# A change to a kernel

A Trainium2 kernel in Tile. Each change is traced through the code before it is run; then its result is given, and at the end why.

## The inputs

From the reference program:

~~~python
D_MODEL = 1024
BATCH = 1
SEQ = 256
DEPTH = 1
N_META = 16
D_MIX = 2 * D_MODEL
SSD_HEAD_DIM = 64
SSD_HEADS = 24
D_SSD = SSD_HEADS * SSD_HEAD_DIM
SSD_GROUPS = 4
SSD_STATE = 128
SSD_CONV = 4
SSD_CHUNK = 128
D_XBC = D_SSD + 2 * SSD_GROUPS * SSD_STATE
D_SC = D_MIX - D_SSD
SC_CONV = 3
D_IN = D_SSD + D_XBC + SSD_HEADS + 3 * D_SC
PEER_HEADS = 8
PEER_KEYS = 128
PEER_EXPERTS = PEER_KEYS * PEER_KEYS
PEER_TOPK = 16
PEER_QDIM = 256
PEER_HALF = PEER_QDIM // 2
PEER_BLOCK = 512
EPS = 1e-6
DEPTH_2 = 2
N_A_LAYERS = DEPTH_2 // 2
N_B_LAYERS = DEPTH_2 - N_A_LAYERS
HG_EXPAND = 128
HG_HEADS = D_MODEL // HG_EXPAND
HG_DV = D_MODEL // HG_HEADS
HG_CHUNK = 32
ATT_HEAD_DIM = 64
ATT_Q_HEADS = D_MODEL // ATT_HEAD_DIM
ATT_KV_HEADS = 2
ATT_GROUP = ATT_Q_HEADS // ATT_KV_HEADS
WINDOW = 128
D_FF = 2816
CONV_WIDTH = 3
F32 = jnp.float32
_drawn_inputs = setup_inputs
def setup_inputs(seed=0):
    out = dict(first_inputs(seed))
    for name, value in second_inputs(seed + 1).items():
        if name != "x":
            out[name + "_2"] = value
    return out
def setup_inputs(seed=0):
    import zlib
    import numpy as np
    out = dict(_drawn_inputs(seed))
    spreads = {}
    factors = {'hg_norm_2': 3.036,
     'hg_lb_logits_2': 7.027,
     'hg_out_norm_2': 5.064,
     'kv_norm_2': 8.0,
     'attn_norm_2': 8.0,
     'attn_sinks_2': 83.793,
     'ffn_norm_2': 2.838,
     'ffn_conv_b_2': 4.368,
     'final_norm_2': 22.842}
    for name, (base, spread) in spreads.items():
        noise = np.random.default_rng([zlib.crc32(name.encode()), seed]).standard_normal(out[name].shape)
        drawn = base * np.exp(spread * noise) if base else spread * noise
        out[name] = __import__('jax').numpy.asarray(drawn.astype(out[name].dtype))
    for name, factor in factors.items():
        out[name] = (out[name] * factor).astype(out[name].dtype)
    return out
~~~

## The kernel

This version passes the check below. Parts that the changes do not touch are left out, as marked.

~~~python
import numpy as np
from contextlib import ExitStack
import concourse.bass as bass
import concourse.tile as tile
from concourse import mybir
import concourse._compat as _compat
def _quiet(msg, *args, **kwargs):
    pass
_compat.warn_once_per_call_stack = _quiet
_compat.log.warn_once_per_call_stack = _quiet
try:
    bass.log.warn_once_per_call_stack = _quiet
except Exception:
    pass
F = mybir.dt.float32
FR = mybir.dt.float32r
# ... lines 17 to 19 left out
OP = mybir.AluOpType
# ... lines 21 to 25 left out
_C = {}
def _consts():
    cols, off = [], 0
    def put(name, arr):
# ... lines 30 to 32 left out
        cols.append(arr)
# ... lines 34 to 39 left out
    put("tri", i[:, None] <= i[None, :])
    put("ugt", i[:, None] > i[None, :])
    second = off
    lev = [np.eye(128)]
    for l in range(7):
        s = 1 << l
        same = (i[:, None] // (2 * s)) == (i[None, :] // (2 * s))
        lev.append(same & ((i[:, None] // s) % 2 == 0) & ((i[None, :] // s) % 2 == 1))
# ... lines 48 to 59 left out
_po = 0
for _n, _w in (("ssd_norm", 12), ("hg_out_norm", 1),
               ("conv_w", 80), ("conv_b", 20), ("sc_w", 12), ("fw0", 66), ("fw1", 66),
               ("fb0", 22), ("fb1", 22), ("lb", 16)):
    _P[_n] = (_po, _w)
    _po += _w
# ... lines 66 to 71 stand in the diff
        return [(0, 0), (0, 1), (1, 0), (0, 2), (0, 3)]
    return [(0, i) for i in range(nq)] + [(1, i) for i in range(nq - 3)]
def layout(inp):
    g = {k: np.asarray(v) for k, v in inp.items()}
    def A(w, c0):
        w = w[:, c0:c0 + 128]
# ... lines 78 to 86 left out
    for what in MIX:
        if what == "d":
            ch.append(A(wdt, 0))
        elif what == "Z":
            ch += zc[zi:zi + 4]
            zi += 4
        elif what == "S":
# ... lines 94 to 113 left out
    for base in (2048, 3072):
        for n in range(2):
            for q in range(4):
                ch.append(Bc(w, base + n * 512, q))
# ... lines 118 to 120 left out
    for l in range(2):
        w = g["ffn_w_up_2"][l]
        ch = []
        for i in range(NFF):
            ch.append(A(w, i * 128))
            ch.append(A(w, 2816 + i * 128))
# ... lines 127 to 165 left out
GAINS = ("g_mix", "g_ffn", "g_final", "hg_norm", "ffn_norm0", "kv_norm", "attn_norm", "ffn_norm1",
         "final_norm")
def build(tc, a, out):
    nc = tc.nc
    top = ExitStack()
    with top:
        const = top.enter_context(tc.tile_pool(name="const", bufs=1))
        wsp = top.enter_context(tc.tile_pool(name="wsp", bufs=3))
# ... lines 174 to 178 left out
        areap = top.enter_context(tc.tile_pool(name="areap", bufs=1, reuse_waits="tile"))
# ... lines 180 to 194 left out
        class Pool:
            def __init__(self, lo, hi, bufs=1):
                self.off, self.hi, self.bufs, self.tags = int(lo * 1024), int(hi * 1024), bufs, {}
            def tile(self, shape, dtype, name=None, tag=None, bufs=None):
                bufs = bufs or self.bufs
                t = self.tags.get(tag or name)
                if t is None:
                    n = 4
                    for d in shape[1:]:
                        n *= d
                    n = (n + 31) // 32 * 32
                    t = self.tags[tag or name] = [[], 0, shape, dtype]
                    for _ in range(bufs):
                        t[0].append(place(self.off, shape, dtype, name))
                        self.off += n
                    assert self.off <= self.hi, (name, self.off, self.hi)
                slots, i, sh, dt_ = t
                assert sh[1:] == shape[1:] and dt_ == dtype, name
                t[1] = i + 1
                x = slots[i % len(slots)]
                return x[:shape[0]] if shape[0] < 128 else x
        V, S, PE, SP = nc.vector, nc.scalar, nc.tensor, nc.sync
        st = {"n": 0, "dma": 0, "split": 0, "done": 0}
        def link(engine, ins):
            if st.get("chain"):
# ... lines 220 to 224 left out
        def mm(o, l, r, start, stop_):
            st["mm"] = PE.matmul(o, l, r, start=start, stop=stop_)
            link("PE", st["mm"])
        def trp(o, x, idn):
            link("PE", PE.transpose(o, x, idn))
        def bank(tag):
            return ps.tile([128, 512], F, name=tag, tag=tag, bufs=4 if tag == "acc" else 2)
        def tied(ins):
            if st.get("tie"):
                tc.add_manual_dep(ins.ins, st["mm"].ins.name, mybir.DependencyInfo(
                    mybir.DependencyClass.NoSync, mybir.DependencyReason.SCHED_ONLY), reason="order")
            return ins
        def tt(o, x, y, op):
            link("V", tied(V.tensor_tensor(out=o, in0=x, in1=y, op=op)))
        def ts(o, x, s1, s2, op0, op1=None):
            if op1 is None:
# ... lines 241 to 245 left out
        def act(o, i, f, **kw):
            link("S", S.activation(o, i, f, **kw))
        def bcast_rows(ap, off, n):
            return bass.AP(tensor=ap.tensor, offset=ap.offset + off, ap=[[0, 128], [1, n]])
        def load_gain(pool, name):
            t = pool.tile([128, 1024], F, name="gain_" + name, bufs=1)
            SP.dma_start(t, bcast_rows(a["gains"], GAINS.index(name) * 1024, 1024))
            return t
        hr = Pool(56, 64)
        hres = hr.tile([128, 2, 1024], F, name="hres")
        xpp = Pool(0, 32, 2)
# ... lines 257 to 263 left out
        SP.dma_start(hres[:, 0], a["x"][:128])
        nc.gpsimd.memset(grow, 0.0)
        SP.dma_start(grow[:1], a["gains"][:1])
        SP.dma_start(cst[:, :128], a["cst"][:, :128])
# ... lines 268 to 275 left out
        def R(n):
            o_, w_ = _R[n]
            return rows[:, o_:o_ + w_]
        ident, iota = C("ident"), C("iota")
        xTh = const.tile([128, 8, 272], FR, name="xTh")
        xTl = const.tile([128, 8, 272], FR, name="xTl")
# ... lines 282 to 288 stand in the diff
        RAW, SA, HB = 4, 2, 3
# ... lines 290 to 299 stand in the diff
        def split_parts():
# ... lines 301 to 313 stand in the diff
                pump_dma()
            return (lambda: act(h, r, AF.Copy)), low
        def pump():
            while st["split"] < min(len(srcs), st["n"] + SA + 1):
                pump_split()
        def wnext():
            pump()
            return take()
        def take():
            n = st["n"]
            st["n"] += 1
            return hs.pop(n), ls.pop(n)
        posts, sides = [], []
        def post(lag, fn):
            posts.append((st["done"] + lag, fn))
        def run_posts(force=False):
            while True:
                due = [p for p in posts if force or p[0] <= st["done"]]
# ... lines 332 to 336 left out
        def add_side(gen, rate=1.0):
            sides.append([gen, rate, 0.0])
        def step_sides():
            for s in list(sides):
                s[2] += s[1]
                while s[2] > 0.0:
# ... lines 343 to 347 left out
                    s[2] -= 1.0 if c is None else c
        def tick():
            st["done"] += 1
            run_posts()
            step_sides()
        def drain():
            run_posts(True)
            while sides:
                step_sides()
                run_posts(True)
# ... lines 358 to 360 left out
        def mm_a(o, hl, rh, rl, c0, n):
            h, l = (x.rearrange("p (k c) -> p k c", k=8) for x in hl)
# ... lines 363 to 370 left out
        def mm_b(o, hl, xh, xl, k0, sl, first, last, nk=2):
            h, l = (x.rearrange("p (k c) -> p k c", k=nk) for x in hl)
            for j in range(nk):
                mm(o, xh[:, k0 + j, sl], h[:, j], first and j == 0, False)
                mm(o, xh[:, k0 + j, sl], l[:, j], False, False)
                mm(o, xl[:, k0 + j, sl], h[:, j], False, last and j == nk - 1)
        def wb(outs, xh, xl, k0, c0, first, last, gap=None):
            hl = wnext()
            for t in range(2):
                mm_b(outs[t], hl, xh, xl, k0, slice(c0 + t * 128, c0 + t * 128 + 128), first, last)
                if gap is not None:
                    gap()
            tick()
        def rstd_of(ssq, n, width, np_=128, eps=EPS, half=None):
# ... lines 385 to 388 left out
            if half is None:
# ... lines 390 to 393 left out
            for _ in range(3):
                if n <= 2:
                    for c in range(n):
                        c = slice(c, c + 1)
# ... lines 398 to 407 left out
        def tr_half(z, n, h, l, c0, np_=128, later=False):
            p = bank("tr").rearrange("p (k t) -> p k t", k=4)[:, :, :np_]
# ... lines 410 to 412 left out
            act(hh, p, AF.Copy)
            low = lambda: tt(l[:, 4 * n:4 * n + 4, c0:c0 + np_], p, hh.bitcast(F), OP.subtract)
# ... lines 415 to 417 left out
        def mm_ak(o, hl, rh, rl, c0, n, ks):
            h, l = (x.rearrange("p (k c) -> p k c", k=8) for x in hl)
# ... lines 420 to 424 left out
        def start_next(h, l, c0, nh, between):
# ... lines 426 to 433 left out
            st["done"] += nh
            return outs
        def scale_of(s2, r):
            rb = rbp.tile([128, 256], F, name="rb")
            if s2 is not None:
                V.tensor_copy(r, rstd_of(s2, 2, 1024))
            p = bank("sm")
# ... lines 441 to 444 left out
            act(rb, p[:, :256], AF.Copy)
            return rb
        def out_phase(pool, xh, xl, c0, ks, res, sets, nh, rs=None, gap=None):
# ... lines 448 to 450 left out
            def A(b, n, p):
                cc = slice(n * 512, n * 512 + 512)
# ... lines 453 to 495 left out
        def last_phase(pool, xh, xl, ks, res, rs, gain):
            ssb = small.tile([128, 2, 4], F, name="ssb4")
            nq = len(ks)
            def A(b, c0, c1, p, i):
                cc = slice(c0, c1)
# ... lines 501 to 504 left out
            for i, q in enumerate(ks):
# ... lines 506 to 512 left out
            parts = (((512, 1024, bank("acc")),), ((512, 768, bank("acc")), (768, 1024, bank("sm"))))
            def piece(hl, k0, b, part, first, last):
                c0, c1, o = part
                h, l = (x.rearrange("p (k c) -> p k c", k=2)[:, :, c0 - 512:c1 - 512] for x in hl)
                sl, o = slice(b * 128, b * 128 + 128), o[:, :c1 - c0]
                for j in range(2):
                    mm(o, xh[:, k0 + j, sl], h[:, j], first and j == 0, False)
                    mm(o, xh[:, k0 + j, sl], l[:, j], False, False)
                    mm(o, xl[:, k0 + j, sl], h[:, j], False, last and j == 1)
            for i, q in enumerate(ks[:-3]):
                hl = wnext()
                for b in range(2):
                    for part in parts[b]:
                        piece(hl, 2 * q, b, part, i == 0, False)
# ... lines 527 to 531 left out
            for b in range(2):
                for k, part in enumerate(parts[b]):
                    for i, hl in enumerate(hls):
                        piece(hl, 2 * ks[nq - 3 + i], b, part, False, i == 2)
# ... lines 536 to 544 left out
                act(zg[b][:, :512], zg[b][:, :512], AF.Copy, scale=r)
                S.dma_start(out[b * 128:(b + 1) * 128, :512], zg[b][:, :512])
                ts(zg[b][:, 512:], zg[b][:, 512:], r, None, OP.mult)
                SP.dma_start(out[b * 128:(b + 1) * 128, 512:], zg[b][:, 512:])
        pump_dma(1)
        SP.dma_start(hres[:, 1], a["x"][128:])
        pump_dma(2)
        SP.dma_start(metat, a["meta"])
        pump_dma()
        SP.dma_start(cst[:, 128:], a["cst"][:, 128:_CST1])
        SP.dma_start(pv, a["pv"])
        SP.dma_start(rows, bcast_rows(a["rows"], 0, 88))
        m1 = Pool(64, AREA)
        cstm = m1.tile([128, _CST2 - _CST1], F, name="cstm")
        SP.dma_start(cstm, a["cst"][:, _CST1:_CST2])
        tri, ugt = (cstm[:, _C[n][0] - _CST1:_C[n][0] - _CST1 + 128] for n in ("tri", "ugt"))
# ... lines 561 to 564 left out
        st["chain"] = True
        idle = bank("sm")
# ... lines 567 to 577 left out
        def products(i, t, part):
            h, l = (x.rearrange("p (k c) -> p k c", k=2) for x in hls[i])
            for k in range(2):
                sl = slice(T0 + t * 128, T0 + t * 128 + 128)
                mm(ppz[t], (xTl if part == 2 else xTh)[:, 2 * i + k, sl], (l if part == 1 else h)[:, k],
# ... lines 583 to 589 left out
        hls.append(take())
# ... lines 591 to 600 left out
        hls.append(take())
# ... lines 602 to 610 left out
        hls.append(take())
# ... lines 612 to 624 left out
        st["done"] += 3
        squares(xpp, metat, ss3[:16, 1:2], 16)
        st["chain"] = False
# ... lines 628 to 630 left out
            tr_half(norm_half(metat, rm[:16], n, 16), n, xTh, xTl, 0, 16)
        mx_ = Pool(0, 32)
        m2 = Pool(32, 56, 2)
        mixh = mx_.tile([128, 16, 256], FR, name="mixh")
        mixl = mx_.tile([128, 16, 256], FR, name="mixl")
        xbc = m1.tile([128, 20, 272], F, name="xbc")
# ... lines 637 to 642 stand in the diff
        btok = m1.tile([128, 2, 512], F, name="btok")
        cbm = m1.tile([128, 2, 4, 128], F, name="cbm")
        xw = m1.tile([128, 2, 1536], F, name="xw")
        xdt = m1.tile([128, 2, 1536], F, name="xdt")
        yy = m1.tile([128, 2, 1536], F, name="yy")
        hv = lambda t: t.rearrange("p (h d) -> p h d", d=64)
# ... lines 649 to 651 left out
        def dt_side(dtr):
            pdt = bank("sm")
# ... lines 654 to 664 left out
            tt(u, pdt3, R("dt_bias")[:, None, :].to_broadcast([128, 3, 24]), OP.add)
            ts(q, u, -1.0, None, OP.mult)
            tt(q, q, u, OP.max)
            act(e, q, AF.Exp, scale=-1.0)
# ... lines 669 to 676 left out
                tt(q, q, z2, OP.mult)
                ts(q, q, 2.0 / n, None, OP.add)
                if n in (11, 5):
                    yield
            tt(q, q, zz, OP.mult)
            V.memset(dt[:, 0], 0.0)
# ... lines 683 to 688 stand in the diff
                mm(pd[:, c * 24:c * 24 + 24], tri, aa[:, c + 1], True, True)
                mm(pd[:, 48 + c * 24:72 + c * 24], ugt, aa[:, c], True, True)
            mm(pd[:, 96:120], ones, aa[:, 1], True, True)
            yield
            act(ecs.rearrange("p c h -> p (c h)"), pd[:, :48], AF.Exp)
# ... lines 694 to 696 left out
        B0, B1 = slice(T0, T0 + 128), slice(T0 + 128, T0 + 256)
        gtab = dram.tile([128 * 128 * 128, 1], F, name="gtab")
        gtv = gtab.rearrange("(a c) o -> a (c o)", a=128)
        zero = m2.tile([128, 256], F, name="zero", bufs=1)
        V.memset(zero, 0.0)
        def zero_side():
            for i in range(16):
                yield
                SP.dma_start(gtv[:, i * 1024:(i + 1) * 1024].rearrange("a (k c) -> a k c", k=4),
                             zero[:, None, :].to_broadcast([128, 4, 256]))
        def ssd_group(g):
            cc = slice(g * 384, (g + 1) * 384)
            hh = slice(6 * g, 6 * g + 6)
            bc = lambda t, n=128: t[:n, :, None].to_broadcast([n, 6, 64])
            iB, iC, iX = g, 4 + g, 8 + 3 * g
            yield from wait(lambda: flag["dt"] and flag["x"] >= 5 * g + 4)
            pA = bank("tr")
            PE.transpose(pA[:16, :128], xbc[:, iB, :16], ident)
            PE.transpose(pA[:, 128:256], xbc[:, iB, B0], ident)
            pB = bank("tr")
            for j in range(3):
                PE.transpose(pB[:16, j * 128:(j + 1) * 128], xbc[:, iX + j, :16], ident)
            pC = bank("sm")
# ... lines 720 to 722 left out
            act(btok[:16, 0, g * 128:(g + 1) * 128], pA[:16, :128], AF.Copy)
            act(btok[:, 1, g * 128:(g + 1) * 128], pA[:, 128:256], AF.Copy)
            tt(hv(xw[:16, 0, cc]), hv(pB[:16, :384]), bc(dt[:, 0, hh], 16), OP.mult)
            tt(cbm[:, :, g], pC[:, :256].rearrange("p (c t) -> p c t", c=2),
               tri[:, None, :].to_broadcast([128, 2, 128]), OP.mult)
# ... lines 728 to 738 stand in the diff
                for j in range(3):
                    PE.transpose(p[:, j * 128:(j + 1) * 128], xbc[:, iX + j, sl], ident)
            ms0 = segm(0)
            yield
            for c, p in ((0, pD), (1, pE)):
                tt(hv(xdt[:, c, cc]), hv(p[:, :384]), bc(dt[:, c + 1, hh]), OP.mult)
                tt(hv(yy[:, c, cc]), hv(p[:, :384]), bc(R("d_skip")[:, hh]), OP.mult)
            def segs(ms, tag):
# ... lines 747 to 754 stand in the diff
            ms1 = segm(1)
            yield
            pl += segs(ms1, "tr")
            tt(hv(xw[:, 0, cc]), hv(xw[:, 0, cc]), bc(eds[:, 0, hh]), OP.mult)
            tt(hv(xw[:, 1, cc]), hv(xdt[:, 0, cc]), bc(eds[:, 1, hh]), OP.mult)
            yield
            lt = []
            for p in pl:
                x = m2.tile([128, 3, 128], F, name="lt", bufs=4)
                act(x, p[:, :384].rearrange("p (h t) -> p h t", h=3), AF.Exp)
                lt.append(x)
            yield
            for i in range(4):
                tt(lt[i], lt[i], cbm[:, i // 2, g][:, None, :].to_broadcast([128, 3, 128]), OP.mult)
            pS0, pS1 = bank("sm"), bank("sm")
# ... lines 770 to 772 left out
            pr0 = m2.tile([128, 384], F, name="pr0", bufs=1)
            pr1 = m2.tile([128, 384], F, name="pr1", bufs=1)
            act(pr0, pS0[:, :384], AF.Copy)
            tt(hv(pr1), hv(pS0[:, :384]), bc(etot[:, hh]), OP.mult)
            tt(pr1, pr1, pS1[:, :384], OP.add)
            def ydiag(c):
                p = bank("tr")
# ... lines 780 to 786 left out
            po0, po1 = bank("sm"), bank("sm")
# ... lines 788 to 790 left out
            for c, py, po in ((0, py0, po0), (1, py1, po1)):
                yt = m2.tile([128, 384], F, name="yt")
# ... lines 793 to 798 left out
            for c in range(2):
                tt(yy[:, c, cc], yy[:, c, cc], zsil[:, c, cc], OP.mult)
                yt = m2.tile([128, 384], F, name="yt")
# ... lines 802 to 804 left out
            for c in range(2):
                act(yy[:, c, cc], yy[:, c, cc], AF.Copy, scale=r[:, c:c + 1])
            yield
            pF, pG = bank("tr"), bank("tr")
# ... lines 809 to 814 left out
            for j in range(3):
                p = (pF[:, :256], pF[:, 256:], pG[:, :256])[j]
                k = 3 * g + j
                gn = P("ssd_norm")[:, k:k + 1]
                act(mixh[:, k], p, AF.Copy, scale=gn)
                stt(mixl[:, k], p, gn, mixh[:, k].bitcast(F), OP.mult, OP.subtract)
# ... lines 821 to 824 left out
        def xbc_chunk(g, j):
# ... lines 826 to 828 left out
            def fn():
                t = xbc[:, c]
                act(t, pp, AF.Identity, scale=cw[:, c, 3:4], bias=cb[:, c:c + 1])
# ... lines 832 to 853 left out
        def dt_chunk():
# ... lines 855 to 857 left out
            def fn():
                act(dtr, ptd[:24], AF.Copy)
                add_side(dt_side(dtr))
            post(1, fn)
        def sc_chunks(i):
            pc = bank("acc")[:, :258]
            wa(pc, xTh, xTl, T0 - 2, 258)
            cs_ = m2.tile([128, 258], F, name="sccs")
            post(1, lambda pc=pc, cs_=cs_: act(cs_, pc, AF.Copy))
            px = bank("acc")[:, :258]
            wa(px, xTh, xTl, T0 - 2, 258)
            ac = m2.tile([128, 256], F, name="scac")
# ... lines 870 to 877 left out
            def fn(pb=pb, ac=ac, i=i):
                tt(ac, pb, ac, OP.mult)
                act(mixh[:, 12 + i], ac, AF.Copy)
            post(1, fn)
            post(2, lambda ac=ac, i=i: tt(mixl[:, 12 + i], ac, mixh[:, 12 + i].bitcast(F), OP.subtract))
        add_side(zero_side(), 0.5)
        z_chunk()
        si = 0
        for what in MIX[1:]:
            if what == "d":
                dt_chunk()
            elif what == "Z":
                for _ in range(4):
                    z_chunk()
            elif what == "S":
                sc_chunks(si)
                si += 1
            else:
                for j in range(5):
                    xbc_chunk(int(what), j)
                add_side(ssd_group(int(what)))
        drain()
        xq = Pool(64, 80)
        xqh = xq.tile([128, 8, 256], FR, name="xqh")
        xql = xq.tile([128, 8, 256], FR, name="xql")
        nzp = Pool(32, 56)
        gffn = load_gain(nzp, "g_ffn")
        heads, s2 = out_phase(nzp, mixh, mixl, 0, (6, 7, 0, 1, 2, 3, 4, 5), hres, [(gffn, xqh, xql, 0)], 3)
        hsp = dram.tile([128, 2, 1024], F, name="hsp")
        SP.dma_start(hsp, hres)
        tp = Pool(128, AREA)
        gp = tp
        HA = 96
        ha, hb0, hb1 = Pool(0, 96), Pool(96, 112), Pool(112, 128)
        hparts = {}
        def Hact(j0, j1, t0, t1):
            r = []
            if j0 < min(j1, HA) and t0 < t1:
                if 0 not in hparts:
                    hparts[0] = ha.tile([128, HA, 256], F, name="hactA")
                je = min(j1, HA)
                r.append((slice(0, je - j0), slice(0, t1 - t0), hparts[0][:, j0:je, t0:t1]))
            lo = max(j0, HA)
            for i, p in ((1, hb0), (2, hb1)):
                ts_, te = max(t0, (i - 1) * 128), min(t1, i * 128)
                if lo < j1 and ts_ < te:
                    if i not in hparts:
                        hparts[i] = p.tile([128, 128 - HA, 128], F, name=f"hactB{i}")
                    r.append((slice(lo - j0, j1 - j0), slice(ts_ - t0, te - t0),
                              hparts[i][:, lo - HA:j1 - HA, ts_ - (i - 1) * 128:te - (i - 1) * 128]))
            return r
# ... lines 929 to 936 left out
        scores = Pool(112, 128).tile([128, 32, 128], F, name="scores")
        def score(tb, c):
            return scores[:, tb * 16 + c]
        def q_post(c, pp, qs, extra=0):
            def f1():
                act(qs[:, 128:384], pp, AF.Copy)
            def f2():
                p = bank("sm")[:, :256].rearrange("p (b k) -> p b k", b=2)
                for b in range(2):
                    mm(p[:, b], qs[:, 128 + b * 128:256 + b * 128], qs[:, :128], True, True)
                def f3():
                    for b in range(2):
                        act(score(b, c), p[:, b], AF.Copy, scale=rq[:, b:b + 1])
# ... lines 950 to 969 left out
        def topk2(tb):
# ... lines 971 to 976 left out
            for r, n, c0, nr in ((0, 16, 0, 1), (1, 8, 16, 1), (2, 5, 24, 1), (3, 4, 29, 1), (4, 3, 33, 1),
                                 (5, 2, 36, 3), (8, 1, 42, 8)):
                shp = [128, 8, nr, n]
                tt(cd[:, :, c0:c0 + nr * n].rearrange("p h (r s) -> p h r s", r=nr),
                   vr[:, :, 0, r:r + nr, None].to_broadcast(shp),
                   vr[:, :, 1, None, :n].to_broadcast(shp), OP.add)
# ... lines 983 to 989 left out
            tt(gt, best, best[:, :, 0:1].to_broadcast([128, 8, 16]), OP.subtract)
# ... lines 991 to 996 left out
            tt(pf[:, 1], place_f, pf[:, 1], OP.subtract)
            for c0, n in ((16, 16), (24, 8), (29, 5), (33, 4), (36, 3), (38, 2), (40, 2), (42, 2)):
# ... lines 999 to 1001 left out
                tt(pf[:, 1], pf[:, 1], step_f, OP.subtract)
# ... lines 1003 to 1007 left out
            tt(gt, gt, gs_[:, :, None].to_broadcast([128, 8, 16]), OP.mult)
            yield
            isel = ih.bitcast(F).rearrange("p (s h) r -> p s h r", s=2)
            for h2 in range(4):
                for s in range(2):
                    eq = gp.tile([128, 8, 64], F, name="cdw", bufs=1)
                    eq = eq.rearrange("p h c -> p (h c)").rearrange("p (h k r) -> p h k r", h=2, k=16)
                    hh = slice(2 * h2, 2 * h2 + 2)
                    tt(eq, iota[:, None, None, :16].to_broadcast([128, 2, 16, 16]),
                       pf[:, s, hh, :, None].to_broadcast([128, 2, 16, 16]), OP.is_equal)
                    yield 0.6
                    tt(eq, eq, ir[:, hh, s, None, :].to_broadcast([128, 2, 16, 16]), OP.mult)
# ... lines 1020 to 1031 left out
            pt = bank("tr")
            for j, src in enumerate((isel[:, 0], isel[:, 1], gt)):
# ... lines 1034 to 1041 left out
        def scatter(h):
            before, head = list(last), []
            for r in range(16):
                c = slice(h * 16 + r, h * 16 + r + 1)
# ... lines 1046 to 1051 left out
                head.append(ins)
            last[:] = head
        def g_side(tb):
            ab, pm = None, None
            for t4 in range(tb * 32, tb * 32 + 34):
                if pm is not None:
# ... lines 1058 to 1060 left out
                    for jj, _, hv_ in Hact(0, J, *tsl):
# ... lines 1062 to 1068 left out
                if ab is not None:
                    q4, A_, B_ = ab
                    pg = bank("sm").rearrange("p (t j) -> p t j", t=4)
# ... lines 1072 to 1075 left out
                if t4 < tb * 32 + 32:
# ... lines 1077 to 1083 left out
                    act(oA, oA, AF.Relu, scale=-1.0, bias=ones[:, 0:1])
                    ab = (t4, oA, oB)
                if late is not None and late[1] < 128:
                    pg, J, tsl = late
                    for jj, _, hv_ in Hact(J, 128, *tsl):
                        act(hv_.rearrange("p j t -> p t j"), pg[:, :, J + jj.start:J + jj.stop], AF.Copy)
                yield 1.2 + 0.004 * ust["J"]
        def paced(gen, rate, tie=False):
            while True:
                st["tie"] = tie
                c = next(gen, 0)
                st["tie"] = False
                if c == 0:
                    return
                yield (1.0 if c is None else c) / rate
# ... lines 1099 to 1104 left out
        skp = Pool(0, 16, 8)
        def sk_load(c):
            qs = skp.tile([128, 384], F, name="qs")
            SP.dma_start(qs[:, :128], a["sk"][c])
            return qs
        rq = rstd_of(s2, 2, 1024)
        def u_norm():
            for b in range(2):
                for n in range(2):
                    cc = slice(n * 512, n * 512 + 512)
# ... lines 1115 to 1118 left out
        add_side(u_norm())
        add_side(peer_side())
# ... lines 1121 to 1130 left out
        def u_post(j2, pp):
            def f1():
                T = ust["T"]
                if T > 128:
                    act(pp[:, :, 128:T], pp[:, :, 128:T], AF.Gelu)
                    def f2():
                        for _, tsl, hv_ in Hact(2 * j2, 2 * j2 + 2, 128, T):
                            tt(hv_, pp[:, :, 128 + tsl.start:128 + tsl.stop], hv_, OP.mult)
                    post(1, f2)
                for t0, t1 in ((0, 256),) if T == 128 else ((0, 128), (T, 256)):
                    for _, tsl, hv_ in Hact(2 * j2, 2 * j2 + 2, t0, t1):
                        act(hv_, pp[:, :, t0 + tsl.start:t0 + tsl.stop], AF.Gelu)
                ust["J"] = 2 * j2 + 2
            post(1, f1)
        gtp = Pool(144, AREA, 2)
        gts = {}
        def g_load(j2):
            gts[j2] = gtp.tile([128, 2, 128], F, name="gts")
            ins = nc.gpsimd.dma_start(gts[j2].rearrange("p j t -> p (j t)"), gtv[:, j2 * 256:(j2 + 1) * 256])
            after(ins, last)
            tc.add_manual_dep(ins.ins, st["mm"].ins.name, mybir.DependencyInfo(
                mybir.DependencyClass.NoSync, mybir.DependencyReason.SCHED_ONLY), reason="order")
        for j2 in range(64):
            if j2 == 61:
                g_load(0)
                g_load(1)
            if j2 == 46:
                while ust["topk"] < 1:
                    step_sides()
            pp = bank("acc").rearrange("p (j t) -> p j t", j=2)
            for j in range(2):
                wa(pp[:, j], xTh, xTl, T0, 256)
# ... lines 1163 to 1179 stand in the diff
            wts[j2] = (wth, wtl)
        def v_mm(j, hl, t, ns=(0, 1)):
            h, l = hl
            wth, wtl = (x[:, j % 2, t * 128:t * 128 + 128] for x in wts[j // 2])
            for n in ns:
                c_ = slice(n * 512, n * 512 + 512)
                mm(pacc[t * 2 + n], wth, h[:, c_], j == 0, False)
                mm(pacc[t * 2 + n], wth, l[:, c_], False, False)
            for n in ns:
                c_ = slice(n * 512, n * 512 + 512)
# ... lines 1190 to 1198 stand in the diff
                SP.dma_start(hold, hsp)
# ... lines 1200 to 1216 stand in the diff
        rbp = Pool(60, 62.25)
        ssv = small.tile([128, 2, 2, 2], F, name="ssv")
        zs = {}
        def v_A(b, n):
            cc = slice(n * 512, n * 512 + 512)
            tt(hold[:, b, cc], hold[:, b, cc], pacc[b * 2 + n], OP.add)
            z = zs[b, n] = nzp.tile([128, 512], F, name="zh0", bufs=4)
            tt(z, hold[:, b, cc], gn["hg_norm"][:, cc], OP.mult)
        def v_B(b, n):
            tr_half(zs[b, n], n, xTh, xTl, T0 + b * 128)
        def v_C(b, n):
            cc = slice(n * 512, n * 512 + 512)
            sq = nzp.tile([128, 512], F, name="sqs", bufs=1)
            act(sq, hold[:, b, cc], AF.Square, accum_out=ssv[:, 0, n, b:b + 1])
            tt(hres2[:, b, cc], hold[:, b, cc], gn["g_final"][:, cc], OP.mult)
            sq = nzp.tile([128, 512], F, name="sqs", bufs=1)
            act(sq, hres2[:, b, cc], AF.Square, accum_out=ssv[:, 1, n, b:b + 1])
        for i, hl in enumerate(hls):
            for t in range(2):
                v_mm(125 + i, hl, t, (0,))
        st["done"] += 3
        v_A(0, 0)
        v_A(1, 0)
        for i, hl in enumerate(hls):
            for t in range(2):
                v_mm(125 + i, hl, t, (1,))
# ... lines 1243 to 1265 left out
        for b in range(2):
            act(hres2[:, b], hres2[:, b], AF.Copy, scale=r1[:, b:b + 1])
        hres = hres2
        lev = C("lev").rearrange("p (l t) -> p l t", l=8)
        hg = Pool(62.25, AREA)
# ... lines 1271 to 1277 left out
        tt(lbe, lbl, lbm[:, None, :].to_broadcast([128, 2, 8]), OP.subtract)
# ... lines 1279 to 1283 left out
        vt = hold
        gsil = hg.tile([128, 2, 1024], F, name="gsil")
        oo = hg.tile([128, 2, 1024], F, name="oo")
        oh = hg.tile([128, 8, 256], FR, name="ohh")
        ol = hg.tile([128, 8, 256], FR, name="ohl")
# ... lines 1289 to 1295 left out
        hf = {"q": -1, "v": -1, "g": -1, "o": -1}
# ... lines 1297 to 1305 left out
        def q_post2(h, pp):
            hb, hi = divmod(h, 4)
            def f1():
                tt(HC[hb][:, hi], pp, rb, OP.mult)
                act(HC[hb][:, hi], HC[hb][:, hi], AF.Silu)
                hf["q"] = h
            post(1, f1)
        def lev_pe(key, qry):
            r = []
            for b in range(2):
                p = bank("sm")
# ... lines 1317 to 1319 left out
                r.append(p.rearrange("p (h t) -> p h t", h=4))
            return r
        def lev_put(hb, l, pr):
            m_ = lev[:, l][:, None, :].to_broadcast([128, 4, 128])
            for b in range(2):
                if l == 0:
                    tt(SC2[hb][b], pr[b], m_, OP.mult)
                else:
                    V.copy_predicated(SC2[hb][b], m_.bitcast(U32), pr[b])
        def hg_batch(hb):
            yield from wait(lambda: hf["q"] >= 4 * hb + 3)
# ... lines 1331 to 1336 left out
            fl = lambda t: t.rearrange("p h n -> p (h n)")
            T = fl(HF[hb])
            for l in range(7):
# ... lines 1340 to 1345 left out
                qv = fl(HQ[hb]).rearrange("p (m two s) -> p m two s", two=2, s=s)
                kv = fl(HK[hb]).rearrange("p (m two s) -> p m two s", two=2, s=s)
                tt(qv[:, :, 1], qv[:, :, 1], Tv[:, :, 0, None].to_broadcast([128, m, s]), OP.mult)
                tt(kv[:, :, 0], kv[:, :, 0], Tv[:, :, 1, None].to_broadcast([128, m, s]), OP.mult)
# ... lines 1350 to 1360 left out
        def hg_outs(hb):
            yield from wait(lambda: hf["v"] >= hb)
# ... lines 1363 to 1384 left out
            yield from wait(lambda: hf["g"] >= hb)
            for b in range(2):
                tt(oo[:, b, cc], oo[:, b, cc], gsil[:, b, cc], OP.mult)
            for k2 in (2 * hb, 2 * hb + 1):
# ... lines 1389 to 1393 left out
                gn = P("hg_out_norm")[:, 0:1]
# ... lines 1395 to 1422 left out
        drain()
# ... lines 1424 to 1427 left out
            fl_ = f1.tile([128, NFF, 256], FR, name="fl")
# ... lines 1429 to 1559 left out
        for i in range(8):
            pq = bank("acc")[:, :256]
# ... lines 1562 to 1589 left out
~~~

## The check

Each version is built for the chip and then run in the instruction-level simulator with its race detector on. The run must end, and the outputs must be finite and agree with the reference within bounds. A version can fail by a data race, a semaphore race, a deadlock, NaN or inf, wrong values, a read of memory that it has not written, or a refusal by the build. The simulator fills memory that was never written with NaN and refuses most reads of bytes that still belong to an earlier tile. Tile gives a tile its slot at its first write; tiles of one tag take their slots in the order in which the code first writes them, while other ready work may be reordered; a deadlock over slots is found when the kernel is built.

## Change 1, to the kernel above

~~~diff
--- before.py
+++ after.py
@@ -66,6 +66,7 @@
 _R = {"dt_bias": (0, 24), "a_log": (24, 24), "d_skip": (48, 24), "sinks": (72, 16)}
 PAIR = [(i + 1, i + 3, i + 4, i + 5) for i in range(4)]
 PAIR += [(5, 7, 8, 9), (6, 8.5, 9, 9.5), (7, 9.5, 10, 10.5), (8, 10, 10.5, 11)]
+SEVEN = (32, 120, 8)
 MIX = "Zd0Z1Z2S3SSS"
 def half_order(nq):
     if nq == 4:
@@ -282,7 +283,13 @@
         srcs = []
         for n, cnt in (("w_in", 45), ("w_out", 16), ("w_q", 16), ("u", 128)):
             srcs += [a[n][i] for i in range(cnt)]
-        srcs += [a["v"][:, i] for i in range(128)]
+        vseq = [("c", j) for j in range(SEVEN[0])]
+        for j in range(*SEVEN):
+            vseq += [("u0", j), ("c", j + 2), ("u1", j), ("c", j + 3), ("c", j + 4), ("u2", j), ("c", j + 5),
+                     ("c", j + 6), ("u3", j), ("c", j + 7)]
+        vseq += [("c", j) for j in range(SEVEN[1], 128)]
+        srcs += [a["v"][:, j] if k == "c" else (k, a["v"][:, j:j + 2]) for k, j in vseq]
+        n_v = len(srcs)
         for n, cnt in (("hg_in", 32), ("hg_out", 8), ("up0", 44), ("dn0", 22), ("w_kv", 2),
                        ("w_aq", 8), ("w_ao", 8), ("up1", 44), ("dn1", 22)):
             srcs += [a[n][i] for i in range(cnt)]
@@ -290,10 +297,39 @@
         raws, hs, ls, spare = {}, {}, {}, {}
         def pump_dma(n=RAW):
             while st["dma"] < min(len(srcs), st["split"] + n):
-                t = wsp.tile([128, 1024], F, name="raw", tag="raw", bufs=RAW)
-                SP.dma_start(t, srcs[st["dma"]])
-                raws[st["dma"]] = t
+                x, i = srcs[st["dma"]], st["dma"]
                 st["dma"] += 1
+                if type(x) is not tuple:
+                    t = raws[i] = wsp.tile([128, 1024], F, name="raw", tag="raw", bufs=RAW)
+                    SP.dma_start(t, x)
+                elif x[0] == "u0":
+                    t = seven()["r"].tile([128, 4, 512], F, name="rawp")
+                    for n in range(2):
+                        SP.dma_start(t[:, 2 * n:2 * n + 2], x[1][:, :, n * 512:n * 512 + 512])
+                    raws[i] = t
+        sv = {}
+        def seven():
+            o = 0 if st["n"] < n_v - 50 else 62
+            if sv.get("o") != o:
+                sv.update(o=o, r=Pool(o, o + 16, 2), t=Pool(o + 16, o + 24), a=Pool(o + 24, o + 31))
+            return sv
+        def unit(k, i):
+            if k == "u0":
+                sv["raw"] = raws.pop(i)
+            r = sv["raw"]
+            fl = lambda t: t.rearrange("p n c -> p (n c)")
+            if k == "u0":
+                return fl(r[:, :2]), 1024
+            if k == "u1":
+                return r[:, 3], 512
+            if k == "u2":
+                t = sv["t1"] = seven()["t"].tile([128, 2, 512], F, name="sum1")
+                tt(t, r[:, 0:4:3], r[:, 2:3].to_broadcast([128, 2, 512]), OP.add)
+                return fl(t), 1024
+            t = seven()["t"].tile([128, 2, 512], F, name="sum2")
+            tt(t[:, 0], sv["t1"][:, 0], r[:, 3], OP.add)
+            tt(t[:, 1], t[:, 0], r[:, 1], OP.add)
+            return fl(t), 1024
         def pump_split():
             for f in split_parts():
                 f()
@@ -301,13 +337,18 @@
             i = st["split"]
             if i >= len(srcs):
                 return ()
+            w = 1024
+            if type(srcs[i]) is tuple:
+                r, w = unit(srcs[i][0], i)
+            else:
+                r = raws.pop(i)
             if i in spare:
                 h, l = (spare[i].tile([128, 1024], FR, name=f"{n}{i}") for n in ("wh", "wl"))
             else:
                 h = wsp.tile([128, 1024], FR, name="wh", tag="wh", bufs=HB)
                 l = wsp.tile([128, 1024], FR, name="wl", tag="wl", bufs=HB)
-            r = raws.pop(i)
             hs[i], ls[i] = h, l
+            h, l = h[:, :w], l[:, :w]
             st["split"] += 1
             def low():
                 tt(l, r, h.bitcast(F), OP.subtract)
@@ -637,6 +678,9 @@
         zsil = m1.tile([128, 2, 1536], F, name="zsil")
         dt = m1.tile([128, 3, 24], F, name="dt")
         aa = m1.tile([128, 3, 24], F, name="aa")
+        aah = m2.tile([128, 2, 24], FR, name="aah", bufs=1)
+        aal = m2.tile([128, 2, 24], F, name="aal", bufs=1)
+        ugtr = m2.tile([128, 128], FR, name="ugtr", bufs=1)
         ecs = m1.tile([128, 2, 24], F, name="ecs")
         eds = m1.tile([128, 2, 24], F, name="eds")
         etot = m1.tile([128, 24], F, name="etot")
@@ -683,6 +727,9 @@
             stt(dt[:, 1:3], u[:, 1:3], 0.0, q[:, 1:3], OP.max, OP.add)
             stt(dt[:16, 0], u[:16, 0], 0.0, q[:16, 0], OP.max, OP.add)
             stt(aa, dt, -1.0, ea[:, None, :].to_broadcast([128, 3, 24]), OP.mult, OP.mult)
+            act(ugtr, ugt, AF.Copy)
+            act(aah, aa[:, 1:], AF.Copy)
+            tt(aal, aa[:, 1:], aah.bitcast(F), OP.subtract)
             yield
             pd = bank("sm")
             for c in range(2):
@@ -728,11 +775,14 @@
             def segm(c):
                 r = []
                 for hf in range(2):
-                    m_ = m2.tile([128, 3, 128], F, name="segm", bufs=4)
+                    h0 = g * 6 + hf * 3
+                    mh = m2.tile([128, 3, 128], FR, name="segh")
+                    ml = m2.tile([128, 3, 128], FR, name="segl")
                     for j in range(3):
-                        h0 = g * 6 + hf * 3 + j
-                        act(m_[:, j], ugt, AF.Copy, scale=aa[:, c + 1, h0:h0 + 1])
-                    r.append(m_)
+                        act(mh[:, j], tri, AF.Copy, scale=aah.bitcast(F)[:, c, h0 + j:h0 + j + 1])
+                    tt(ml, tri[:, None, :].to_broadcast([128, 3, 128]),
+                       aal[:, c, h0:h0 + 3, None].to_broadcast([128, 3, 128]), OP.mult)
+                    r.append((mh, ml))
                 return r
             pD, pE = bank("tr"), bank("tr")
             for p, sl in ((pD, B0), (pE, B1)):
@@ -747,8 +797,8 @@
                 r = []
                 for hf in range(2):
                     p = bank(tag)
-                    for j in range(3):
-                        mm(p[:, j * 128:(j + 1) * 128], ms[hf][:, j], tri, True, True)
+                    for k in range(2):
+                        mm(p[:, :384], ugtr, ms[hf][k].rearrange("p h t -> p (h t)"), k == 0, k == 1)
                     r.append(p)
                 return r
             pl = segs(ms0, "sm")
@@ -1163,17 +1213,32 @@
             u_post(j2, pp)
         drain()
         wp = Pool(128, 136, 2)
-        spare[333] = Pool(136, 144)
+        spare[n_v] = Pool(136, 144)
         pacc = [bank("acc") for _ in range(4)]
         wts = {}
         def w_split(j2):
             wth = wp.tile([128, 2, 256], FR, name="wth")
-            wtl = wp.tile([128, 2, 256], FR, name="wtl")
             g = gts.pop(j2)
             for _, tsl, hv_ in Hact(2 * j2, 2 * j2 + 2, 0, 128):
                 tt(hv_, hv_, g, OP.mult)
             if j2 + 2 < 64:
                 g_load(j2 + 2)
+            if 2 * j2 in range(*SEVEN):
+                p = seven()["a"]
+                sh, sl = (p.tile([128, 7, 128], FR, name=n) for n in ("sevh", "sevl"))
+                (b0,), (b1,) = (Hact(2 * j2, 2 * j2 + 2, t * 128, t * 128 + 128) for t in range(2))
+                b0, b1 = b0[2], b1[2]
+                z = wth.bitcast(F).rearrange("p j (s t) -> p (j s) t", s=2)
+                tt(z[:, 0], b1[:, 0], b1[:, 1], OP.subtract)
+                tt(z[:, 2], b0[:, 0], b1[:, 0], OP.subtract)
+                tt(z[:, 1], z[:, 0], b0[:, 0], OP.subtract)
+                tt(z[:, 3], z[:, 1], b0[:, 1], OP.add)
+                for c, x in ((slice(0, 2), b0), (slice(2, 3), b1[:, 1:]), (slice(3, 7), z)):
+                    act(sh[:, c], x, AF.Copy)
+                    tt(sl[:, c], x, sh[:, c].bitcast(F), OP.subtract)
+                wts[j2] = (sh, sl)
+                return
+            wtl = wp.tile([128, 2, 256], FR, name="wtl")
             for _, tsl, hv_ in Hact(2 * j2, 2 * j2 + 2, 0, 256):
                 act(wth[:, :, tsl], hv_, AF.Copy)
                 tt(wtl[:, :, tsl], hv_, wth[:, :, tsl].bitcast(F), OP.subtract)
@@ -1190,9 +1255,42 @@
                 mm(pacc[t * 2 + n], wtl, h[:, c_], False, j == 127)
         b2 = Pool(0, 62)
         gn = {}
+        pq = [bank(t) for t in ("tr", "tr", "sm", "sm")]
+        UNITS = {"u0": ((0, pq[0]), (1, pacc[0])), "u1": ((6, pacc[1]),), "u2": ((3, pq[1]), (5, pq[3])),
+                 "u3": ((4, pq[2]), (2, pacc[2]))}
+        def u_mm(k, j, hl):
+            h, l = hl
+            for n, (i, o) in enumerate(UNITS[k]):
+                c_ = slice(n * 512, n * 512 + 512)
+                sh, sl = (x[:, i] for x in wts[j // 2])
+                own = any(o is x for x in pq)
+                mm(o, sh, h[:, c_], own and j == SEVEN[0], False)
+                mm(o, sh, l[:, c_], False, False)
+                mm(o, sl, h[:, c_], False, own and j == SEVEN[1] - SEVEN[2])
+        def combine():
+            p = Pool(62, 66)
+            u2, u3 = (p.tile([128, 512], F, name=n) for n in ("u2", "u3"))
+            P1, P5, P6, P7 = pq
+            at_b = lambda b, n: hold[:, b, n * 512:n * 512 + 512]
+            for o, x, y, op in ((at_b(0, 0), at_b(0, 0), P1, OP.add), (u2, P1, None, None),
+                                (u2, u2, P6, OP.add), (at_b(0, 1), at_b(0, 1), P5, OP.add),
+                                (at_b(1, 1), at_b(1, 1), P5, OP.add), (u3, u2, P7, OP.add),
+                                (at_b(0, 1), at_b(0, 1), u2, OP.subtract),
+                                (at_b(1, 0), at_b(1, 0), u3, OP.add),
+                                (at_b(1, 1), at_b(1, 1), u3, OP.subtract)):
+                if y is None:
+                    act(o, x, AF.Copy)
+                else:
+                    tt(o, x, y, op)
+                yield 0.5
         w_split(0)
-        for j in range(125):
-            if j == 97:
+        need = []
+        for k, j in vseq:
+            if j // 2 not in need:
+                need.append(j // 2)
+        for k, j in vseq[:-3]:
+            if k != "u0" and j == 97 + (j - 97) % 2 and "hold" not in gn:
+                gn["hold"] = None
                 hold = b2.tile([128, 2, 1024], F, name="hold")
                 hres2 = b2.tile([128, 2, 1024], F, name="hres2")
                 cst2 = b2.tile([128, _CST.shape[1] - _CST2], F, name="cst2")
@@ -1200,17 +1298,25 @@
                 SP.dma_start(cst2, a["cst"][:, _CST2:])
                 for g in ("g_final", "hg_norm"):
                     gn[g] = load_gain(b2, g)
-            if j in (103, 107, 111, 115, 119):
+            if k == "c" and j in (103, 107, 111, 115, 119):
                 g = GAINS[4 + (j - 103) // 4]
                 gn[g] = load_gain(b2, g)
-            if j == 105:
+            if k == "c" and j == 106:
                 tt(gn["hg_norm"], gn["hg_norm"], gn["g_final"], OP.mult)
             hl = wnext()
-            for t in range(2):
-                v_mm(j, hl, t)
+            if k == "c":
+                for t in range(2):
+                    v_mm(j, hl, t)
+            else:
+                u_mm(k, j, hl)
             tick()
-            if j % 2 == 0 and j // 2 + 1 < 64:
-                w_split(j // 2 + 1)
+            if (k == "c" and j % 2 == 0) or k == "u0" or (k == "u3" and False):
+                i = need.index(j // 2)
+                if i + 1 < len(need):
+                    w_split(need[i + 1])
+            if k == "u3" and j == SEVEN[1] - SEVEN[2]:
+                add_side(combine(), 1.0)
+        drain()
         pump()
         hls = [take() for _ in range(3)]
         nzp = Pool(50, 62)
~~~

### Trace

1. Hunks in order.
 - `SEVEN = (32, 120, 8)`: starts 32, 40, …, 112, eleven blocks.
 - `vseq` replaces the 128 v chunks; `n_v` records its end.
 - `pump_dma`, `seven`, `unit`: tags `rawp`, `sum1`, `sum2` in area pools at offset `o`.
 - `split_parts`: width `w`.
 - `aah`, `aal`, `ugtr` in `m2`; `segm`/`segs` use a high/low pair (`segh`, `segl`).
 - `w_split`: `sevh`, `sevl` in `seven()["a"]`.
 - `pq` takes two "tr" and two "sm" banks; `u_mm`, `combine`.
 - The v loop runs over `vseq[:-3]`, with `need`, the moved `hold` load, and `drain()`.

2. Counts. `vseq` has 32 + 11·10 + 8 = 150 entries. Before it come 45+16+16+128 = 205, so `n_v` = 355. The old `spare[333]` was 205+128, so `spare[n_v]` names the same first hg_in chunk. The last three entries are c 125 to 127, matching `v_mm(125 + i, …)`.

3. Is the seven-product algebra right? `rawp` holds B11, B21, B12, B22 in slots 0 to 3. `sh` holds A11, A12, A22, then z0 = A21−A22, z1 = z0−A11, z2 = A11−A21, z3 = z1+A12. P1 = A11·B11, P5 = z0(B11+B12), P6 = z1(B11+B12+B22), P7 = z2(B12+B22).
 - C12 = z3·B22 + P5 − P1 − P6 = A12·B22 + A11·B12.
 - P1+P6+P7 = A21·B11 − A22(B11+B12+B22). Adding A22 times the full sum gives C21, and P5 minus it gives C22.
 - `combine` does exactly these. The products close correctly.

4. PSUM flags. `pacc` opens at j == 0 (c 0 is first) and closes at c 127; the u products enter with start False. Each `pq` bank opens at j == 32 and closes at j == 112, one group per bank. With four "acc" banks that makes eight banks; `drain()` precedes the phase, so no printed side competes for "tr"/"sm". `combine` reads one PSUM operand per instruction, which VectorE allows.

5. Width of u1: `r[:, 3]` is 512 wide and `h[:, :w]` matches; `u_mm` for u1 has only n = 0 and reads columns 0 to 511, which were written.

6. Segm hunk. Before: lhsT = ugt·a, rhs = tri. Now: lhsT = `ugtr`, rhs = tri·a. The sum over k is the same. `aah` index c equals the old `aa[:, c + 1]`. The output is 384 fp32, under one bank. `segh` has two slots, and each `segm` call takes two; `segs(ms0, "sm")` is written before `segm(1)`, so reuse is ordered.

7. `m2` space, limit 24·1024 = 24576 bytes. Printed tiles: zero 1024, segh+segl 6144, lt 6144, pr0+pr1 3072, yt 3072, sccs 2112, scac 2048, new 192+192+512 = 896. The sum is 24512. It fits by 64 bytes if no unseen `m2` tile exists; the left-out lines decide that.

8. Area use. `hactA` is `ha.tile([128, HA, 256])` in `Pool(0, 96)`: row j occupies KiB j to j+1, first half for token block 0, second half for block 1. The seven pools overlay that area, so the question is whether the rows beneath are already read.
 - First trip: the u0 32 DMA is pumped when split ≥ 234, n about 231, in the c 26 neighbourhood; KiB 0 to 8 hold rows 0 to 7, long read.
 - `w_split(16)` runs after c 30 (n = 236), and `a` sits at KiB 24 to 31. Rows 24 to 30 were read by `w_split` 12 to 15. These bytes are free in byte terms, though `hactA` as one tile still has readers. The lines of `place` and the meaning of `reuse_waits="tile"` are left out, so that is not judged.

9. The switch: `o = 0 if st["n"] < n_v - 50 else 62`, so it flips at n = 305. The block for j = 80 starts at index 32+60 = 92; its entries are u0, c82, u1, c83, c84, u2, c85, c86, u3, c87. c86 is index 99, and after its `wnext()` n = 205+100 = 305. Because 86 is even, `need.index(43)` gives 43 and `w_split(44)` is called with n = 305. 88 is in `range(*SEVEN)`, and 305 < 305 is false, so `seven()` returns o = 62.

10. Where do `sevh` and `sevl` land then? `a=Pool(o + 24, o + 31)` is KiB 86 to 93. Each is 7·128·4 = 3584 bytes, so `sevh` covers 86 to 89.5 and `sevl` 89.5 to 93. Rows 88 and 89 (KiB 88 to 90) are the inputs of this very call; rows 90, 91 and 92 belong to `w_split(45)` and `w_split(46)`, not yet written in program order.

11. Running that call. z is computed first from b0 and b1 into `wth`; good. Then c = 0:2: `act(sh[:, 0:2], b0)` writes KiB 86 to 87, and `tt(sl[:, 0:2], …)` writes KiB 89.5 to 90.5. Next `act(sh[:, 2:3], b1[:, 1:])` reads row 89, block 1, at KiB 89.5 to 90, which the previous line has just replaced with low parts of b0. So A22 is wrong. The last `sl[:, 3:7]` fills KiB 91 to 93. `w_split(45)` then reads rows 90 and 91 as low-part residue, multiplies the token-0 halves by g, and feeds them to `v_mm`; row 92 goes the same way in `w_split(46)`.

12. Could an order save it? Any byte-based dependency keeps program order, which puts the destructive write before the reads. The reads cannot be earlier, since `w_split(45)` is called only after u0 88. The residues are finite, so no NaN arises from them. The lost terms are gate products of six of 128 row blocks.

13. Other overlays. `rawp` at 62 to 78 and sums at 78 to 86 come after rows below 86 are read. `w_split(48)` reuses 86 to 93 after row 95 is read. `hold` is loaded at c 98 (index 113), when KiB 0 to 62 has been abandoned. `combine` at 62 to 66 comes after the last u3. These close.

14. Weighing. The fault of steps 9 to 11 is certain on every schedule: `sevl` overwrites live rows 89 to 92 of `hactA`. With overlays by byte, as the layout presumes, the values read there are finite and wrong. If `place` retires `hactA` as a whole tile, the earlier o = 0 overlays could instead deadlock at build, or the later read be refused; unprinted lines decide. The forecast is wrong values.

Verdict before the run: it gives wrong values (chance of passing: 9 in 100).

### Result

The version deadlocked.

~~~text
DeadlockException: Deadlock detected!
Tile rawp_9213 (needed by I-9215, InstDMACopy from kernel.py::308) is waiting for a slot of tag 'area_72_133' of pool 'areap' (bufs=1); live tiles on the bytes of that tag's free slots: hactA_3470.
Tile rawp_9214 (needed by I-9409, InstDMACopy from kernel.py::308) is waiting for a slot of tag 'area_72_134' of pool 'areap' (bufs=1); live tiles on the bytes of that tag's free slots: hactA_3470.
Tile rawp_10636 (needed by I-10638, InstDMACopy from kernel.py::308) is waiting for a slot of tag 'area_72_150' of pool 'areap' (bufs=1); live tiles on the bytes of that tag's free slots: hactA_3470.
Tile rawp_10637 (needed by I-10828, InstDMACopy from kernel.py::308) is waiting for a slot of tag 'area_72_151' of pool 'areap' (bufs=1); live tiles on the bytes of that tag's free slots: hactA_3470.
Tile gain_kv_norm_10988 (needed by I-10989, InstDMACopy from kernel.py::253) is waiting for a slot of tag 'area_72_161' of pool 'areap' (bufs=1); live tiles on the bytes of that tag's free slots: hactA_3470.
Tile gain_attn_norm_11105 (needed by I-11106, InstDMACopy from kernel.py::253) is waiting for a slot of tag 'area_72_162' of pool 'areap' (bufs=1); live tiles on the bytes of that tag's free slots: hactA_3470.
Tile gain_ffn_norm1_11172 (needed by I-11173, InstDMACopy from kernel.py::253) is waiting for a slot of tag 'area_72_163' of pool 'areap' (bufs=1); live tiles on the bytes of that tag's free slots: hactA_3470.
Tile gain_final_norm_11285 (needed by I-11286, InstDMACopy from kernel.py::253) is waiting for a slot of tag 'area_72_164' of pool 'areap' (bufs=1); live tiles on the bytes of that tag's free slots: hactA_3470.
Tile sevh_9310 (needed by I-9318, InstActivation from kernel.py::248) is waiting for a slot of tag 'area_72_136' of pool 'areap' (bufs=1); live tiles on the bytes of that tag's free slots: hactA_3470.
[cut]
~~~

## Trying a fix

The printed part of the message names `rawp`, `sevh` and four gain tiles, each waiting for bytes held by the live `hactA_3470`; the rest is cut. `Hact` makes rows 0 to 95 one tile, last used in `w_split(47)`. That call lies beyond `w_split(16)`, whose `sevh` needs KiB 24 to 27.5, so neither can finish. The change's area pools in `seven()` set this off. A repair can release read rows earlier, which splitting that tile does without needing new space. Two slips hide behind it. Steps 9 to 11 hold: `w_split(44)` lands on live rows. Also, `sevh` and `sevl` have one slot each, and `w_split(20)`, called after c 38, overwrites them before u3 32 reads them; every block but the last repeats this.

~~~diff
--- before.py
+++ after.py
@@ -287,5 +287,5 @@
         for j in range(*SEVEN):
             vseq += [("u0", j), ("c", j + 2), ("u1", j), ("c", j + 3), ("c", j + 4), ("u2", j), ("c", j + 5),
-                     ("c", j + 6), ("u3", j), ("c", j + 7)]
+                     ("u3", j), ("c", j + 6), ("c", j + 7)]
         vseq += [("c", j) for j in range(SEVEN[1], 128)]
         srcs += [a["v"][:, j] if k == "c" else (k, a["v"][:, j:j + 2]) for k, j in vseq]
@@ -312,5 +312,5 @@
             o = 0 if st["n"] < n_v - 50 else 62
             if sv.get("o") != o:
-                sv.update(o=o, r=Pool(o, o + 16, 2), t=Pool(o + 16, o + 24), a=Pool(o + 24, o + 31))
+                sv.update(o=o, r=Pool(o, o + 16, 2), t=Pool(o + 16, o + 24))
             return sv
         def unit(k, i):
@@ -963,9 +963,10 @@
         def Hact(j0, j1, t0, t1):
             r = []
-            if j0 < min(j1, HA) and t0 < t1:
-                if 0 not in hparts:
-                    hparts[0] = ha.tile([128, HA, 256], F, name="hactA")
-                je = min(j1, HA)
-                r.append((slice(0, je - j0), slice(0, t1 - t0), hparts[0][:, j0:je, t0:t1]))
+            for ja, jb in ((0, 16), (16, 32), (32, 88), (88, HA)):
+                js, je = max(j0, ja), min(j1, jb)
+                if js < je and t0 < t1:
+                    if ja not in hparts:
+                        hparts[ja] = ha.tile([128, jb - ja, 256], F, name=f"hactA{ja}")
+                    r.append((slice(js - j0, je - j0), slice(0, t1 - t0), hparts[ja][:, js - ja:je - ja, t0:t1]))
             lo = max(j0, HA)
             for i, p in ((1, hb0), (2, hb1)):
@@ -1225,5 +1226,8 @@
                 g_load(j2 + 2)
             if 2 * j2 in range(*SEVEN):
-                p = seven()["a"]
+                oa = 24 if 2 * j2 < 96 else 86
+                if sv.get("oa") != oa:
+                    sv.update(oa=oa, a=Pool(oa, oa + 7))
+                p = sv["a"]
                 sh, sl = (p.tile([128, 7, 128], FR, name=n) for n in ("sevh", "sevl"))
                 (b0,), (b1,) = (Hact(2 * j2, 2 * j2 + 2, t * 128, t * 128 + 128) for t in range(2))
~~~

Rows 0 to 15 are read before the first `rawp` load, rows 16 to 31 before `w_split(16)`, rows 32 to 87 before the sums at 78 to 86. `w_split(44)` stays at KiB 24 to 31, last read by u3 88, before `hold` is loaded at c 98; `w_split(48)` follows the last read of row 95. With u3 ahead of c j+6, one slot suffices. Risks are left-out users of `hparts`, overlapping group sides in the new segment tiles, and rounding of the seven products. Passing is likelier than not. Chance of passing: 66 in 100.

The patched version was refused by the build.

~~~text
DOES NOT COMPILE: [INTERNAL_ERROR] [NCC_INLA001] Unhandled exception with message: === BIR verification failed ===
Reason: Instruction output is consumed by FP32r matmult I-8796 but is not rounded to FP32r
Instruction: I-9414
Opcode: TensorTensor
Instruction Source: (TensorTensor: I-9414)Source Kernel "kernel:"File "kernel.py",line 239
Output index: 0
Argument AP:
Access Pattern: [[512,128],[1,128]]
Offset: 0
Memory Location: {wth_8782}@SB<0,210624>(128x2048)#Internal DebugInfo: <wth_8782||[128, 2, 256]>
[cut]
~~~

### A second try, on top of the first

The first fault is gone: the scheduler finished, and a second fault that the deadlock hid now shows. The build says that the output of `I-9414`, a TensorTensor from line 239, is not rounded to FP32r, yet its location `wth_8782` feeds the FP32r matmul `I-8796`. The change writes z through `wth.bitcast(F)`, 128 fp32 values at offset 0, as `z[:, 0]` is. The pool hands out one `wth` tile repeatedly, so that tile also feeds `v_mm`. The message is cut after this instruction, but all four z writes share the slip. Their values need an fp32 tile that no matmul reads; rounding them would lose the low parts. After A11, A12 and A22 are split, the four half rows in `Hact` are free for z0 to z3 and cost no space.

~~~diff
--- before.py
+++ after.py
@@ -1219,5 +1219,4 @@
         wts = {}
         def w_split(j2):
-            wth = wp.tile([128, 2, 256], FR, name="wth")
             g = gts.pop(j2)
             for _, tsl, hv_ in Hact(2 * j2, 2 * j2 + 2, 0, 128):
@@ -1233,15 +1232,18 @@
                 (b0,), (b1,) = (Hact(2 * j2, 2 * j2 + 2, t * 128, t * 128 + 128) for t in range(2))
                 b0, b1 = b0[2], b1[2]
-                z = wth.bitcast(F).rearrange("p j (s t) -> p (j s) t", s=2)
-                tt(z[:, 0], b1[:, 0], b1[:, 1], OP.subtract)
-                tt(z[:, 2], b0[:, 0], b1[:, 0], OP.subtract)
-                tt(z[:, 1], z[:, 0], b0[:, 0], OP.subtract)
-                tt(z[:, 3], z[:, 1], b0[:, 1], OP.add)
-                for c, x in ((slice(0, 2), b0), (slice(2, 3), b1[:, 1:]), (slice(3, 7), z)):
-                    act(sh[:, c], x, AF.Copy)
-                    tt(sl[:, c], x, sh[:, c].bitcast(F), OP.subtract)
+                def parts(i, x):
+                    act(sh[:, i], x, AF.Copy)
+                    tt(sl[:, i], x, sh[:, i].bitcast(F), OP.subtract)
+                for i, x in ((0, b0[:, 0]), (1, b0[:, 1]), (2, b1[:, 1])):
+                    parts(i, x)
+                tt(b1[:, 1], b1[:, 0], b1[:, 1], OP.subtract)
+                tt(b1[:, 0], b0[:, 0], b1[:, 0], OP.subtract)
+                tt(b0[:, 0], b1[:, 1], b0[:, 0], OP.subtract)
+                tt(b0[:, 1], b0[:, 0], b0[:, 1], OP.add)
+                for i, x in ((3, b1[:, 1]), (4, b0[:, 0]), (5, b1[:, 0]), (6, b0[:, 1])):
+                    parts(i, x)
                 wts[j2] = (sh, sl)
                 return
-            wtl = wp.tile([128, 2, 256], FR, name="wtl")
+            wth, wtl = (wp.tile([128, 2, 256], FR, name=n) for n in ("wth", "wtl"))
             for _, tsl, hv_ in Hact(2 * j2, 2 * j2 + 2, 0, 256):
                 act(wth[:, :, tsl], hv_, AF.Copy)
~~~

No fp32 result now enters a tile that a matmul reads. Each in-place line overwrites only its own input: z0 replaces A22, z2 replaces A21, z1 replaces A11, z3 replaces A12, and every split of an original comes first. `wth` and `wtl` now advance together, and neighbouring ordinary pairs still alternate slots. No row is read again after its `w_split`. Remaining risks are another refusal in the cut text, rounding, and the segment rewrite. Chance of passing: 76 in 100.

The patched version passed the check.

The pass confirms that the patch cures both refusals; it was not run on a chip. The moved `a` pool and u3's new place passed only together with the split. The first try's "every block but the last repeats this" is wrong for the block of j = 80 too: by step 9 `w_split(44)` took a new pair at KiB 86 to 93, so it left the pair that u3 80 reads alone. Its "Steps 9 to 11 hold" is true of the places and bytes only, not of step 11's "good" on the z writes. "a tile that a matmul reads" should say FP32r: fp32 `aa` feeds `mm`. `wth` has two slots, not "one". `for n in range(2)` in `pump_dma` still overwrites the lookahead `n`.

## Why change 1 failed

By the deadlock report, bytes under a placed tile come free only after that tile's last use. Before the change the `b2` tiles at KiB 0 to 62 were first written at c 97 or later, after `w_split(47)` at c 92.

The second rule is the build's: an arithmetic result, such as the `TensorTensor` output of `I-9414`, in a tile that an FP32r matmul reads must be rounded to FP32r, which a write through `bitcast(F)` is not.

On a chip. The build stops while the instructions are being ordered, so no program exists and nothing reaches a chip.

The trace in hindsight. Step 8 had the place and left it: it said that the meaning of `reuse_waits="tile"` is left out and so "is not judged". The argument itself is printed, `hactA` is one `ha.tile([128, HA, 256]…)`, and `act(sh[:, c], x, AF.Copy)` reads `b0` from it. Read together, the one-tile `hactA` and that read of `b0` point to `sevh` waiting on a tile that its own first write must read.

Steps 11 and 12 assumed reuse by byte. Under release by whole tile, `sevl` cannot be written over live rows, so that outcome is unreachable. Step 12's "six of 128 row blocks" is also too many on its own terms: rows 89 to 92 are four. Step 14 named the deadlock but ranked it second, and its "certain on every schedule" is false, since no schedule exists. Step 13's ground for `rawp` and the sums is false too: rows that have been read do not free their bytes while the tile lives.

Step 11 also called the z writes into `wth` "good", which the build refused. No step compared u3's read of `sevh` and `sevl` with the next block's write to the same single slots. The arithmetic of step 9 holds; the patched version keeps the switch for `rawp` and the sums, and moves the `a` pool's switch to the block of j = 96.

To carry over. When a change places new tiles on bytes of a large tile that is read piece by piece, and reuse waits for whole tiles, compare each new tile's first write with the old tile's last reader. If that first write reads the old tile, or if that last reader waits for it, the build deadlocks. Check also that no plain fp32 arithmetic result, such as a `TensorTensor` output, goes into a tile that an FP32r matmul reads.
